# A change to a kernel

A Trainium2 kernel in raw Bass. Each change is traced through the code before it is run; then its result is given, and at the end why.

## The inputs

From the reference program:

~~~python
D_MODEL = 1024
BATCH = 1
SEQ = 256
DEPTH = 1
D_MIX = D_MODEL
D_CONV = D_MIX // 2
CONV_GROUPS = 8
D_GLA = D_MIX - D_CONV
GLA_HEADS = 4
HEAD_V = D_GLA // GLA_HEADS
HEAD_K = HEAD_V // 2
D_GLA_K = GLA_HEADS * HEAD_K
GATE_RANK = 16
GATE_NORMALIZER = 16.0
CHUNK = 64
D_FF = 2816
CONV_WIDTH = 3
EPS = 1e-6
SPLIT_SIZES = (D_CONV, D_CONV, D_CONV,
               D_GLA_K, D_GLA_K, D_GLA, D_GLA,
               GATE_RANK, GATE_RANK)
D_IN = sum(SPLIT_SIZES)
DEPTH_2 = 2
HEAD_DIM = 64
N_HEADS_TOTAL = D_MODEL // HEAD_DIM
N_HEADS_FOX = N_HEADS_TOTAL // 2
N_HEADS_SB = N_HEADS_TOTAL - N_HEADS_FOX
N_HEADS_SWA = N_HEADS_TOTAL
N_KV_SWA = max(1, N_HEADS_SWA // 8)
WINDOW = 128
Q_BLOCK = 128
ROPE_THETA = 500000.0
ROPE_DIM = HEAD_DIM // 4
D_FF_2 = ((8 * D_MODEL // 3 + 127) // 128) * 128
N_EXPERTS = 8
TOP_K = 2
D_FF_EXPERT = 7 * D_MODEL // 2
D_PLE = 256
LN_EPS = 1e-5
N_EVEN = (DEPTH_2 + 1) // 2
N_ODD = DEPTH_2 // 2
DEEPNORM_ALPHA = (2.0 * DEPTH_2) ** 0.25
def setup_inputs(seed=0):
    out = dict(first_inputs(seed))
    for name, value in second_inputs(seed + 1).items():
        if name != "x":
            out[name + "_2"] = value
    return out
def setup_inputs(seed=0):
    import zlib
    import numpy as np
    out = dict(_drawn_inputs(seed))
    spreads = {}
    factors = {'gate_bias_fwd': 3.655, 'gate_bias_bwd': 3.135, 'c_sinks_2': 7.821, 'router_b_2': 6.476}
    for name, (base, spread) in spreads.items():
        noise = np.random.default_rng([zlib.crc32(name.encode()), seed]).standard_normal(out[name].shape)
        drawn = base * np.exp(spread * noise) if base else spread * noise
        out[name] = jnp.asarray(drawn.astype(out[name].dtype))
    for name, factor in factors.items():
        out[name] = (out[name] * factor).astype(out[name].dtype)
    return out
~~~

## The kernel

This version passes the check below. Parts that the changes do not touch are left out, as marked.

~~~python
from contextlib import ExitStack
import concourse.bass as bass
from concourse import mybir
ALU = mybir.AluOpType
ACT = mybir.ActivationFunctionType
F32 = mybir.dt.float32
F32R = mybir.dt.float32r
I32 = mybir.dt.int32
U32 = mybir.dt.uint32
AX_X = mybir.AxisListType.X
P = 128
SEQ, D = 256, 1024
NT = SEQ // P
KD = D // P
# ... lines 15 to 18 left out
GLA_HEADS, HEAD_K, HEAD_V, GLA_CHUNK, RANK = 4, 64, 128, 64, 16
N_GK = GLA_HEADS * HEAD_K
C_GB, C_GC, C_GV, C_Q, C_K, C_V, C_GO, C_LR = 0, 512, 1024, 1536, 1792, 2048, 2560, 3072
D_IN = 3104
# ... lines 23 to 28 left out
FOX_W = N_AB * DH
AB_IN = 6 * FOX_W + N_AB
AB_QA, AB_KA, AB_VA, AB_FA = 0, FOX_W, 2 * FOX_W, 3 * FOX_W
# ... lines 32 to 36 left out
N_EXP, D_EXP, D_PLE = 8, 3584, 256
KE = D_EXP // P
ITEMS = N_EXP + 3
ALPHA = 4.0 ** 0.25
SB_SETS = 3
# ... lines 42 to 48 stand in the diff
        step = min(k, CHUNK // n) if n < NB else CHUNK // NB
        return (n0, n, [(k0, min(step, k - k0), m) for k0 in range(0, k, step)])
    def project(m, k, n):
        return [wide(m, k, n0, min(NB, n - n0)) for n0 in range(0, n, NB)]
    def gated(m):
        out = []
        for n0 in range(0, D_FF, NB):
            n = min(NB, D_FF - n0)
            out += [wide(m, KD, n0, n), wide(m, KD, D_FF + n0, n)]
        return out
    def ple(i):
# ... lines 60 to 66 stand in the diff
        ("ple0", ple(0)),
        ("qkv", project(w["qkv"], KD, SWA_IN)), ("c_out", project(w["c_out"], KD, D)),
        ("moe", []), ("ple1", ple(1)),
# ... lines 70 to 74 left out
def build(nc, a, out, upto="end"):
    weights = dict(
        w_in=a["w_in"][0], w_out=a["w_out"][0], w_up=a["w_up"][0], w_down=a["w_down"][0],
        ab_in=a["ab_w_in_2"][0], ab_out=a["ab_w_out_2"][0], ffn_up=a["ffn_w_gate_up_2"][0],
        ffn_down=a["ffn_w_down_2"][0], qkv=a["c_w_qkv_2"][0], c_out=a["c_w_out_2"][0],
# ... lines 80 to 83 left out
    stop = len(N_STREAM) if upto == "end" else N_STREAM.index(upto) + 1
    plan = weight_plan(weights)[:stop]
    live = set(N_STREAM[:stop])
    phase, chunk0 = {}, {}
    c = b = 0
    for name, blocks in plan:
        phase[name], chunk0[name] = [], c
        for n0, n, pieces in blocks:
            phase[name].append((b, c, n0, n, pieces))
# ... lines 93 to 95 left out
    LOOPS = {"w_in": (3, 2 * NB), "ab_in": (3, 2 * NB), "w_up": (5, NB), "ffn_up": (5, NB)}
    with ExitStack() as ctx:
# ... lines 98 to 118 left out
        def S(name):
            if name not in sems:
                sems[name] = ctx.enter_context(nc.semaphore(name))
            return sems[name]
# ... lines 123 to 143 left out
        route_i = sb("route_i", [P, 4], I32)
# ... lines 145 to 148 left out
        (p0, logd, tmp0, cum, e1, e2, e3, qk0, conv_w, gate_w, dec, ss8) = layout(
            at_phase, ("p0", [P, NT, D_IN], F32), ("logd", [P, NT, NB], F32), ("tmp0", [P, NT, NB], F32),
            ("cum", [P, 4, SEQ], F32), ("e1", [P, 4, SEQ], F32), ("e2", [P, 4, SEQ], F32),
            ("e3", [P, 4, SEQ], F32), ("qk0", [P, 4, SEQ], F32), ("conv_w", [P, 3, D_HALF], F32),
            ("gate_w", [2 * RANK + 1, 2 * N_GK], F32), ("dec", [P, 4, 4], F32), ("ss8", [P, 3, 8], F32))
        o_logd = at_phase + nbytes([P, NT, D_IN])
        (kout, st, lrt) = layout(
            o_logd, ("kout", [P, NT, NB], F32),
            ("st", [P, 2, 2, 2 * NT, P], F32),
            ("lrt", [2 * RANK + 1, SEQ], F32))
# ... lines 159 to 163 left out
        (p1, qk1, pt, stick, mask_fox, neg_head, ct, fbias, lf, cq, smx, mask_sb, keep_sb) = layout(
            at_phase, ("p1", [P, NT, AB_IN], F32), ("qk1", [P, 8, SEQ], F32), ("pt", [P, 2, SCW], F32),
            ("stick", [P, SB_SETS, 2, SCW], F32), ("mask_fox", [P, SCW], F32), ("neg_head", [P, N_AB, P], F32),
            ("ct", [P, SEQ], F32), ("fbias", [P, N_AB], F32), ("lf", [P, 3, NT, N_AB], F32),
            ("cq", [P, NT, N_AB], F32), ("smx", [P, 6, NT, N_AB], F32), ("mask_sb", [P, SCW], F32),
            ("keep_sb", [P, SCW], F32))
# ... lines 170 to 179 left out
        (xn_hi, xn_lo, xg_hi, xg_lo, mh_hi, mh_lo, mg, mh, rw) = layout(
            at_phase, ("xn_hi", [P, NT, D], F32R), ("xn_lo", [P, NT, D], F32R), ("xg_hi", [P, KD, P], F32R),
            ("xg_lo", [P, KD, P], F32R), ("mh_hi", [P, KE, P], F32R), ("mh_lo", [P, KE, P], F32R),
            ("mg", [P, NB], F32), ("mh", [P, 2, NB], F32), ("rw", [P, KD, N_EXP], F32))
# ... lines 184 to 186 left out
        psum = ctx.enter_context(nc.psum_tensor("psum", [P, 8, NB], F32))
        acc = [[psum[:, 2 * s + t, :] for t in range(NT)] for s in range(2)]
        scr = psum[:, 4:8, :]
# ... lines 190 to 206 left out
        def split_loop(eng, name, body, me=None, unroll=False):
            bl = phase[name]
            if name in LOOPS and not unroll:
                trips, _ = LOOPS[name]
                with eng.Fori(0, trips) as i:
# ... lines 212 to 224 left out
        def wait_used(eng, c, r=0):
            eng.wait_ge(S("w_used"), RING + c + RING * r)
        def wait_evacuated(eng, bb, r=0):
            eng.wait_ge(S(f"acc_free{bb % 2}"), bb // 2 + 2 + r)
        def last_block(name):
# ... lines 230 to 239 stand in the diff
                sp.dma_start(x[:, t, :], a["x"][0, t * P:(t + 1) * P, :]).then_inc(S(f"x_landed{t}"), 16)
            def load(k, r, src, nk, n):
# ... lines 242 to 244 left out
            def loads(name, r0=0):
                def body(blocks, r):
                    for _, cc, n0, n, ps in blocks:
                        for i, (k0, nk, m) in enumerate(ps):
# ... lines 249 to 255 stand in the diff
                    k = N_BEFORE_MOE
                    for j in range(MOE_PAIRS):
# ... lines 258 to 268 left out
                with sp.Fori(0, N_EXP) as i:
                    expert(i, i * R_ITEM)
                sp.wait_ge(S("routed"), 1)
                n_items = sp.value_load(route_i[0:1, 3:4], min_val=N_EXP, max_val=ITEMS)
                for j in range(ITEMS - N_EXP):
                    with sp.If(n_items > N_EXP + j):
                        e = sp.value_load(route_i[0:1, j:j + 1], min_val=0, max_val=N_EXP - 1)
                        expert(e, (N_EXP + j) * R_ITEM)
                    sp.end_ifs()
                if "ple1" in live:
                    loads("ple1", n_items * R_ITEM)
# ... lines 280 to 292 left out
        def _(pool):
# ... lines 294 to 312 left out
            pool.dma_start(rb_row[:], a["router_b_2"].broadcast_to([P, N_EXP])).then_inc(S("rb_landed"), 16)
            pool.memset(gate_w[:], 0.0)
# ... lines 315 to 320 left out
            for src, r, cc in (("gate_up_fwd", 0, 0), ("gate_up_bwd", RANK, N_GK)):
                pool.dma_start(gate_w[r:r + RANK, cc:cc + N_GK], a[src][0]).then_inc(S("gate_w_landed"), 16)
            for src, cc in (("gate_bias_fwd", 0), ("gate_bias_bwd", N_GK)):
                pool.dma_start(gate_w[2 * RANK:2 * RANK + 1, cc:cc + N_GK], a[src]).then_inc(S("gate_w_landed"), 16)
# ... lines 325 to 327 left out
            keep(tri_fwd[:], [[1, P]], 0, -1)
            keep(tri_bwd[:], [[-1, P]], 0, 1)
# ... lines 330 to 336 stand in the diff
            ya = y[:, :, 0:D_HALF]
            one(pool.tensor_tensor(gc, gc, gv, ALU.mult))
# ... lines 339 to 344 left out
            for dst, tap in ((ya, 2), (gv, 0), (gc, 1)):
                for t in range(NT):
                    pool.tensor_tensor(dst[:, t, :], dst[:, t, :], conv_w[:, tap, :], ALU.mult)
            one(None)
            one(pool.tensor_tensor(gv, gv, gc, ALU.add))
            one(pool.tensor_tensor(ya, ya, gv, ALU.add))
            pool.tensor_tensor(ya, ya, p0[:, :, C_GB:C_GB + D_HALF], ALU.mult).then_inc(S("ya_ready"), 1)
# ... lines 352 to 357 stand in the diff
                gain_row(3)
            if "ab_in" in live:
                for i in (4, 5):
                    gain_row(i)
                wait_phase_evacuated(pool, "w_down")
# ... lines 363 to 374 left out
            if "ffn_up" in live:
                for i in (6, 7):
                    gain_row(i)
            if "qkv" in live:
# ... lines 379 to 388 left out
                keep(mask_swa[:, P:SCW], [[1, SEQ]], -1, -1, NEG)
                pool.drain().then_inc(S("swa_mask_ready"), 1)
# ... lines 391 to 398 stand in the diff
            for s in range(2):
                act.sem_inc(S(f"acc_free{s}"), 1)
            def copy(o, i, func=ACT.Copy, **kw):
                return act.activation(o, i, func, **kw)
# ... lines 403 to 406 left out
            def round_to(c, r=0):
                while me.chunk < (c if me.looping else min(c, me.cap)):
                    round_chunk(me.chunk, r, CHUNK if me.looping else width[me.chunk])
                    me.chunk += 1
# ... lines 411 to 413 left out
            def operand(m):
                for j in range(4):
                    act.wait_ge(S("t_ready"), 4 * m + j + 1)
                    copy(xt_hi[:, 4 * (j % 2):4 * (j % 2) + 4, (j // 2) * P:(j // 2 + 1) * P],
                         scr[:, j, :].rearrange("p (k n) -> p k n", n=P)).then_inc(S("xt_hi_ready"), 1)
            def evacuate(name, dst):
                def body(blocks, r):
                    for bb, cc, n0, n, ps in blocks:
                        round_to(cc + len(ps) + 2, r)
                        wait_used(act, cc + len(ps), r)
                        for t in range(NT):
                            i = copy(dst[:, t, sl(ncol(name, n0, r), n)], acc[bb % 2][t][:, 0:n])
                        i.then_inc(S(f"acc_free{bb % 2}"), 1)
                split_loop(act, name, body, me)
            def log_sigmoid_tail(o, z):
                copy(o, z, ACT.Abs)
                act.drain()
                copy(o, o, ACT.Exp, scale=-1.0)
                act.drain()
                return copy(o, o, ACT.Ln, bias=1.0)
            def squares(name):
                for bb, cc, n0, n, ps in phase[name]:
                    round_to(cc + len(ps) + 2)
                    wait_used(act, cc + len(ps))
                    for t in range(NT):
                        col = 8 + NT * (n0 // NB) + t
                        copy(y[:, t, n0:n0 + n], acc[bb % 2][t][:, 0:n], ACT.Square, accum_out=stat[:, col:col + 1])
# ... lines 441 to 446 left out
            def pace(name):
                for bb, cc, n0, n, ps in phase[name]:
                    round_to(cc + len(ps) + 2)
# ... lines 450 to 464 stand in the diff
            act.wait_ge(S("cum_rest"), 1)
            copy(e3[:], e3[:], ACT.Exp).then_inc(S("gla_exp"), 1)
# ... lines 467 to 471 left out
            i.then_inc(S("q_half_ready"), 1)
            for t in range(NT):
# ... lines 474 to 480 stand in the diff
            copy(e2[:], psum[:, 0:4, 0:SEQ], ACT.Square).then_inc(S("o_sq"), 1)
            act.wait_ge(S("o_ms"), 1)
            copy(ss8[:, 1, :], ss8[:, 0, :], ACT.Sqrt).then_inc(S("o_root"), 1)
            operand(1)
            squares("w_out")
            root(1)
            def up_conv(blocks, r):
                (bg, cg, n0, n, _), (bv, cv, _, _, _) = blocks
                j, nc_ = n0 // NB, n // P
                end = cv + (cv - cg)
                def middle_tap(h, u, bb):
                    for k in range(nc_):
                        ch = h * KF + 4 * j + k
                        i = copy(u[:, k, :], acc_t(bb % 2, k), scale=cw[:, 1, ch:ch + 1])
                    i.then_inc(S("tap_mid"), 1)
                round_to(cv + 2)
# ... lines 497 to 505 left out
                round_to(end + 2)
# ... lines 507 to 528 left out
            if "ab_in" in live:
# ... lines 530 to 532 left out
                log_sigmoid_tail(lf[:, 1, :, :], lf[:, 0, :, :]).then_inc(S("lf_ln"), 1)
                for g in range(2):
                    for tile in range(4):
                        act.wait_ge(S("ab_t"), 4 * g + tile + 1)
                        copy(qk1[:, 2 * tile:2 * tile + 2, :], scr[:, tile, :].rearrange("p (f n) -> p f n", n=SEQ),
                             scale=DH ** -0.5 if tile < 2 else 1.0).then_inc(S("qk1_ready"), 1)
                softmax(0, s_all, smx)
                def sb_log(g):
                    act.wait_ge(S("sb_z"), g + 1)
                    log_sigmoid_tail(stick[:, g % SB_SETS], sb_banks(g)).then_inc(S("sb_ln"), 1)
# ... lines 543 to 569 left out
            def round_p(i):
                act.wait_ge(S("p_t"), i + 1)
                copy(ppt_hi[:], scr[:, 3, :].rearrange("p (k n) -> p k n", n=SEQ)).then_inc(S("ppt_hi_ready"), 1)
# ... lines 573 to 579 left out
            def ple(i, m, r=0):
                blocks = phase[f"ple{i}"]
                round_to(blocks[0][1] + RING, r)
                for bb, cc, n0, n, ps in blocks[0:2]:
                    wait_used(act, cc + len(ps), r)
                    for t in range(NT):
                        j = copy(p_out[:, t, n0:n0 + n], acc[bb % 2][t])
                    j.then_inc(S(f"acc_free{bb % 2}"), 1)
                operand(m)
                for q, (bb, cc, n0, n, ps) in enumerate(blocks[2:4]):
                    round_to(cc + len(ps) + 2, r)
                    wait_used(act, cc + len(ps), r)
                    for t in range(NT):
                        copy(sig[:, q, t, :], acc[bb % 2][t], ACT.Sigmoid).then_inc(S("sig_ready"), 1)
                    act.drain().then_inc(S(f"acc_free{bb % 2}"), 1)
# ... lines 595 to 615 left out
            def rounds(k0, k1, r):
                for k in range(k0, k1):
                    round_chunk(N_BEFORE_MOE + k, r, item_width(k))
            def take_item(n, k, r):
                act.wait_ge(S("gathered"), 3 * n + 1)
                copy(xg_hi[:], scr[:, 2:4, :].rearrange("p b (k n) -> p (b k) n", n=P)).then_inc(S("xg_hi_ready"), 1)
                rounds(k, k + 2, r)
                act.wait_ge(S("gathered"), 3 * n + 3)
                copy(selt[:], scr[:, 2, 0:SEQ])
                copy(gslot[:], scr[:, 2, SEQ:SEQ + 1]).then_inc(S("selt_ready"), 1)
            def item(i):
                c0, r = N_BEFORE_MOE, i * R_ITEM
                for j in range(MOE_PAIRS):
# ... lines 629 to 632 left out
                    rounds(4 * j + 4, 4 * j + 6, r)
# ... lines 634 to 637 left out
                    rounds(4 * j + 6, 4 * j + 8, r)
# ... lines 639 to 643 left out
                for n in range(2):
                    end = MOE_UP_CHUNKS + len(MOE_DOWN) * (n + 1)
                    rounds(k, end + 2, r)
# ... lines 647 to 649 left out
                        .then_inc(S("ys_hi_ready"), 1)
                take_item(i + 1, k, r)
            if "moe" in live:
# ... lines 653 to 663 stand in the diff
                        item(i)
                    act.end_ifs()
                me.cap = N_STATIC
                root(7)
            if "ple1" in live:
                me.chunk += RING
                ple(1, 10, n_items * R_ITEM)
        @block.vector
        def _(dve):
            me = Place()
            dve.sem_inc(S("lo_ready"), RING)
            TT, STT, TS = dve.tensor_tensor, dve.scalar_tensor_tensor, dve.tensor_scalar
            used_rows = [0]
            def split_chunk(k, r, n):
                dve.wait_ge(S("hi_ready"), k + 1 + RING * r)
                TT(w_lo[:, k % RING, 0:n], w_raw[:, k % RING, 0:n], w_hi[:, k % RING, 0:n].bitcast(F32), ALU.subtract)\
                    .then_inc(S("lo_ready"), 1)
            def round_to(c, r=0):
                while me.chunk < (c if me.looping else min(c, me.cap)):
                    split_chunk(me.chunk, r, CHUNK if me.looping else width[me.chunk])
                    me.chunk += 1
            def operand(m):
                for j in range(4):
                    dve.wait_ge(S("xt_hi_ready"), 4 * m + j + 1)
                    o = (slice(None), slice(4 * (j % 2), 4 * (j % 2) + 4), slice((j // 2) * P, (j // 2 + 1) * P))
                    TT(xt_lo[o], scr[:, j, :].rearrange("p (k n) -> p k n", n=P), xt_hi[o].bitcast(F32), ALU.subtract)\
# ... lines 690 to 709 left out
            def rms_after(n, i, name, done):
# ... lines 711 to 715 left out
                for t in range(NT):
                    for bb, _, n0, w_, _ in phase[name]:
                        k = STT(y[:, t, n0:n0 + w_], acc[bb % 2][t], stat[:, 4 + t:5 + t], g[:, n0:n0 + w_], ALU.mult, ALU.mult)
                        if t == NT - 1:
                            k.then_inc(S(f"acc_free{bb % 2}"), 1)
# ... lines 721 to 731 left out
            def follow_add(name):
                for bb, cc, n0, n, ps in phase[name]:
                    round_to(cc + len(ps) + 2)
                    wait_used(dve, cc + len(ps))
                    add_half(n0 // NB, lambda t: acc[bb % 2][t])
                    dve.sem_inc(S(f"acc_free{bb % 2}"), 1)
            def layer_norm(n, i, src=x):
# ... lines 739 to 742 left out
                TS(stat[:, 0:2], stat[:, 9:12:2], LN_EPS, None, ALU.add)
                inverse_root(n)
                g, b_ = row(i), row(i + 1)
                for t in range(NT):
                    STT(x[:, t, :], src[:, t, :], stat[:, 8 + 2 * t:9 + 2 * t], g, ALU.subtract, ALU.mult)
                    dve.drain()
                    STT(x[:, t, :], x[:, t, :], stat[:, 4 + t:5 + t], b_, ALU.mult, ALU.add)
                    dve.drain().then_inc(S("t_source"), 1)
                dve.sem_inc(S("gain_used"), 2)
            def follow(name):
                def body(blocks, r):
                    for bb, cc, n0, n, ps in blocks:
# ... lines 755 to 768 stand in the diff
            dve.drain().then_inc(S("cum_ready"), 1)
            chunks = lambda t: t.rearrange("p f (c n) -> p f c n", n=GLA_CHUNK)
            for d, last in ((0, GLA_CHUNK - 1), (1, 0)):
                for f in (2 * d, 2 * d + 1):
                    v = chunks(cum[:])[:, f, :, :]
                    i = TT(chunks(e3[:])[:, f, :, :], v[:, :, last:last + 1].broadcast_to([P, 4, GLA_CHUNK]), v, ALU.subtract)
# ... lines 775 to 780 left out
            for n, (e, q) in enumerate(((e1, 0), (e2, 2), (e3, 2))):
                dve.wait_ge(S("gla_exp"), n + 1)
                for d in range(2):
                    i = TT(e[:, 2 * d:2 * d + 2, :], e[:, 2 * d:2 * d + 2, :], qk0[:, q:q + 2, :], ALU.mult)
# ... lines 785 to 808 left out
            TS(ss8[:, 0, :], ss8[:, 2, :], 1.0 / HEAD_V, RMS_EPS, ALU.mult, ALU.add).then_inc(S("o_ms"), 1)
# ... lines 810 to 831 left out
            rms_after(1, 1, "w_out", "x_tile")
            def up_conv(blocks, r):
                (bg, cg, n0, n, _), (bv, cv, _, _, _) = blocks
                j, nc_ = n0 // NB, n // P
                def outer_taps(h, u, bb):
# ... lines 837 to 843 left out
                    dve.sem_inc(S(f"acc_free{bb % 2}"), 1)
# ... lines 845 to 853 left out
            def split_h(q, j, nc_):
                dve.wait_ge(S("ht_hi_ready"), q + 1)
                o = (slice(None), slice(4 * j, 4 * j + nc_))
                TT(ht_lo[o], uv[:, 0:nc_, :], ht_hi[o].bitcast(F32), ALU.subtract).then_inc(S("ht_ready"), 1)
# ... lines 858 to 904 left out
            if "ab_in" in live:
                operand(3)
                follow("ab_in")
                wait_phase_evacuated(dve, "ab_in")
# ... lines 909 to 921 left out
                wide = lambda m: m[:].unsqueeze(1).broadcast_to([P, 2, SCW])
# ... lines 923 to 951 left out
            def up_gated(blocks, r):
# ... lines 953 to 958 left out
                TT(uv[:, 0:nc_, :], ug[:, 0:nc_, :], acc_tall(bv % 2, nc_), ALU.mult).then_inc(S(f"acc_free{bv % 2}"), 1)
# ... lines 960 to 987 left out
            if "qkv" in live:
# ... lines 989 to 991 left out
                wait_phase_evacuated(dve, "qkv")
# ... lines 993 to 1019 left out
            def splits(k0, k1, r):
                for k in range(k0, k1):
                    split_chunk(N_BEFORE_MOE + k, r, item_width(k))
            def select(n):
                for t in range(NT):
                    dve.tensor_copy(cur[:, t:t + 1], slotc[:, bass.ds(n + t * ITEMS, 1)])
                    dve.tensor_copy(cur[:, 2 + t:3 + t], combc[:, bass.ds(n + t * ITEMS, 1)])
                dve.drain()
                for t in range(NT):
                    TS(sel[:, t, :], slot_row[:], cur[:, t:t + 1], None, ALU.is_equal)
                dve.drain().then_inc(S("sel_ready"), 1)
            def take_item(n, k, r):
                dve.wait_ge(S("gathered"), 3 * n + 2)
                dve.tensor_copy(xg_lo[:], scr[:, 0:2, :].rearrange("p b (k n) -> p (b k) n", n=P)).then_inc(S("xg_ready"), 1)
                splits(k, k + 2, r)
            def item(i):
                c0, r = N_BEFORE_MOE, i * R_ITEM
                for j in range(MOE_PAIRS):
# ... lines 1038 to 1044 left out
                    TT(mh[:, j % 2, :], mg[:], psum[:, 2 * (j % 2) + 1, :], ALU.mult).then_inc(S("mh_ready"), 1)
# ... lines 1046 to 1063 left out
                take_item(i + 1, k, r)
                dve.drain()
            def lo_h(i, j):
                dve.wait_ge(S("mh_hi_ready"), MOE_PAIRS * i + j + 1)
                TT(mh_lo[:, 4 * j:4 * j + 4, :], psum[:, 6 + j % 2, :].rearrange("p (k n) -> p k n", n=P),
                   mh_hi[:, 4 * j:4 * j + 4, :].bitcast(F32), ALU.subtract).then_inc(S("mh_split"), 1)
            tok = lambda c, w=N_EXP: route[:, c:c + NT * w].rearrange("p (t e) -> p t e", e=w)
# ... lines 1071 to 1075 left out
            cnt, over, over_before, pick, tmp8, eid8, one8 = (row8(k) for k in range(7))
            eidf = route[:, 226:230]
            cur = route[:, 230:234]
            idxf = route[:, 234:250].rearrange("p (t e) -> p t e", e=8)
            if "moe" in live:
                operand(9)
                dve.wait_ge(S("xn_hi_ready"), 1)
                TT(xn_lo[:], x[:], xn_hi[:].bitcast(F32), ALU.subtract)
                TS(y[:], x[:], ALPHA, None, ALU.mult)
                dve.memset(slotc[:, NT * ITEMS:], 0.0)
                dve.sem_inc(S("y_added"), 2)
                dve.memset(one8, 1.0)
                dve.tensor_copy(eid8, slot_row[:, 0:N_EXP])
# ... lines 1089 to 1094 stand in the diff
                for t in range(NT):
                    dve.max(top8[:, t, :], logits[:, t, :])
                dve.drain()
                TT(gap.unsqueeze(2), top8[:, :, 1:2], top8[:, :, 0:1], ALU.subtract)
# ... lines 1099 to 1103 left out
                for k, hot in ((0, hot1), (1, hot2)):
                    TT(hot, eid8.unsqueeze(1).broadcast_to([P, NT, N_EXP]), idxf[:, :, k:k + 1].broadcast_to([P, NT, N_EXP]),
                       ALU.is_equal)
                dve.drain()
                TT(selm, hot1, hot2, ALU.add)
                dve.drain().then_inc(S("chosen"), 1)
                dve.wait_ge(S("top_exp"), 1)
                TS(g2, gap_e, 1.0, None, ALU.add)
# ... lines 1112 to 1114 left out
                TT(g2, g1, gap_e, ALU.mult)
                dve.drain()
                for hot, g in ((hot1, g1), (hot2, g2)):
                    TT(hot, hot, g.unsqueeze(2).broadcast_to([P, NT, N_EXP]), ALU.mult)
                dve.drain()
                TT(comb, hot1, hot2, ALU.add)
                dve.wait_ge(S("ranks"), 1)
                TS(rank1, scr[:, 1, 0:NT * N_EXP].rearrange("p (t e) -> p t e", e=N_EXP), 1.0, None, ALU.add)
                dve.tensor_copy(cnt, scr[:, 1, 16:24])
                dve.drain()
# ... lines 1125 to 1139 stand in the diff
                    TT(pick, pick, over, ALU.mult)
                    dve.drain()
                    TT(tmp8, pick, eid8, ALU.mult)
                    dve.drain()
                    dve.reduce_sum(eidf[:, k:k + 1], tmp8, AX_X)
                    for src, dst in ((rank1, sc), (comb, cc_)):
                        TT(hot1, src, pick.unsqueeze(1).broadcast_to([P, NT, N_EXP]), ALU.mult)
                        dve.drain()
                        dve.reduce_sum(dst[:, :, N_EXP + k], hot1, AX_X)
# ... lines 1149 to 1160 stand in the diff
                    dve.end_ifs()
                me.cap = N_STATIC
                for t in range(NT):
# ... lines 1164 to 1166 left out
            if "ple1" in live:
                r = n_items * R_ITEM
# ... lines 1169 to 1171 left out
        def _(pe):
            pe.sem_inc(S("w_used"), RING)
            mm = pe.matmul
            def products(bl, r, hi, lo, r4=None, used=None):
                bb, cc, n0, n, ps = bl
                ra = 0 if r4 is not None else r
                rc = r if r4 is None else r4
                pe.wait_ge(S(f"acc_free{bb % 2}"), bb // 2 + 1 + ra)
                kmax = ps[-1][0] + ps[-1][1] - 1
                for i, (k0, nk, _) in enumerate(ps):
                    slot = (cc + i) % RING
                    pe.wait_ge(S("lo_ready"), RING + cc + i + 1 + RING * rc)
# ... lines 1184 to 1195 left out
            def products_t(bl, r):
                bb, cc, n0, n, ps = bl
                pe.wait_ge(S(f"acc_free{bb % 2}"), bb // 2 + 1 + r)
                for i, (k0, nk, _) in enumerate(ps):
                    slot = (cc + i) % RING
                    pe.wait_ge(S("lo_ready"), RING + cc + i + 1 + RING * r)
                    for kk in range(nk):
                        k = k0 + kk
                        for c_ in range(n // P):
                            cols = slice(kk * n + c_ * P, kk * n + (c_ + 1) * P)
                            o = acc_t(bb % 2, c_)
                            mm(o, w_hi[:, slot, cols], xt_hi[:, k, :], start=(k == 0 and c_ % 2 == 0), stop=False,
                               skip_group_check=True)
                            mm(o, w_hi[:, slot, cols], xt_lo[:, k, :], start=False, stop=False, skip_group_check=True)
                            m = mm(o, w_lo[:, slot, cols], xt_hi[:, k, :], start=False, stop=(k == KD - 1),
                                   skip_group_check=True)
                    m.then_inc(S("w_used"), 1)
            xh = lambda k, t: xt_hi[:, k, t * P:(t + 1) * P]
            xl = lambda k, t: xt_lo[:, k, t * P:(t + 1) * P]
            hh = lambda k, t: ht_hi[:, k, t * P:(t + 1) * P]
            hl = lambda k, t: ht_lo[:, k, t * P:(t + 1) * P]
            def turn(o, i):
                return pe.transpose(o, i, ident[:])
            def operand(m, src):
                if m == 0:
                    pe.wait_ge(S("ident_ready"), 1)
                for t in range(NT):
                    pe.wait_ge(S("t_source"), NT * m + t + 1)
                    for g in range(2):
                        for k in range(4):
                            i = turn(scr[:, 2 * t + g, k * P:(k + 1) * P], src[:, t, (4 * g + k) * P:(4 * g + k + 1) * P])
                        i.then_inc(S("t_ready"), 1)
                pe.wait_ge(S("xt_ready"), 4 * (m + 1))
# ... lines 1229 to 1251 stand in the diff
                for t in range(NT):
                    o = (g % 2) * SEQ + t * P
# ... lines 1254 to 1259 stand in the diff
                for h in range(GLA_HEADS):
                    lane = slice(HEAD_K * (h % 2), HEAD_K * (h % 2 + 1))
# ... lines 1262 to 1267 left out
            for t in range(NT):
                for g in range(4):
                    i = turn(scr[:, 3 * t, g * P:(g + 1) * P], e3[:, g, t * P:(t + 1) * P])
                i.then_inc(S("kout_t"), 1)
            pe.wait_ge(S("kout_ready"), 2)
            for g in range(4):
                for c_ in ((0, 1, 2) if g < 2 else (3, 2, 1)):
                    lane = slice(GLA_CHUNK * (c_ % 2), GLA_CHUNK * (c_ % 2 + 1))
                    for hp in range(2):
                        h = 2 * (g % 2) + hp
                        i = mm(kv_place(g, c_)[HEAD_K * hp:HEAD_K * (hp + 1), :],
                               kout[lane, c_ // 2, g * P + hp * HEAD_K:g * P + (hp + 1) * HEAD_K],
                               p0[lane, c_ // 2, C_V + h * HEAD_V:C_V + (h + 1) * HEAD_V], start=True, stop=True)
# ... lines 1281 to 1303 left out
            if "w_up" in live:
                pe.wait_ge(S("cw_landed"), 16)
                wait_phase_evacuated(pe, "w_out")
# ... lines 1307 to 1312 left out
            if "w_down" in live:
                project("w_down", hh, hl, lambda k0: pe.wait_ge(S("ht_ready"), k0 // 4 + 1))
            def scores(q, queries, keys):
                for h in range(8):
                    if q or h >= 4:
                        pe.wait_ge(S("at_s"), 8 * q + h - 3 if h >= 4 else 8 * q)
                    b_ = scr[:, h % 4, :]
# ... lines 1320 to 1324 left out
            def attend(q, probs, values, pt_):
# ... lines 1326 to 1333 left out
                for h in range(8):
# ... lines 1335 to 1337 left out
                    for k in range(3):
                        i = turn(psum[:, h % 2, k * P:(k + 1) * P], probs[:, h, k * P:(k + 1) * P])
                    i.then_inc(S("at_t"), 1)
                    if h:
# ... lines 1342 to 1350 stand in the diff
                mm(psum[:, 0, N_AB:2 * N_AB], ones[:], l0, start=True, stop=False)
                mm(psum[:, 0, N_AB:2 * N_AB], tri_incl[:], l1, start=False, stop=True)
# ... lines 1353 to 1371 stand in the diff
                turn_qk(1, AB_QS, AB_KS)
                def breaks(g):
# ... lines 1374 to 1390 left out
                def weigh(g):
                    pe.wait_ge(S("sb_a"), g + 1)
                    for u in range(2):
                        h = 2 * g + u
                        o = slice(h * DH, (h + 1) * DH)
                        v = lambda t: p1[:, t, AB_VS + h * DH:AB_VS + (h + 1) * DH]
# ... lines 1397 to 1429 left out
            if "ffn_down" in live:
                project("ffn_down", hh, hl, lambda k0: pe.wait_ge(S("ht_ready"), KP + k0 // 4 + 1))
# ... lines 1432 to 1530 left out
            if "moe" in live:
                operand(9, x)
                pe.wait_ge(S("rw_landed"), 16)
                for t in range(NT):
                    for k in range(KD):
                        for q, part in enumerate((xt_hi, xt_lo)):
                            m = mm(scr[:, 0, t * N_EXP:(t + 1) * N_EXP], part[:, k, t * P:(t + 1) * P].bitcast(F32), rw[:, k, :],
                                   start=(k == 0 and q == 0), stop=(k == KD - 1 and q == 1))
# ... lines 1539 to 1541 left out
                sm = lambda t: route[:, 80 + 8 * t:88 + 8 * t]
                mm(scr[:, 1, 0:8], tri_excl[:], sm(0), start=True, stop=True)
                mm(scr[:, 1, 8:16], ones[:], sm(0), start=True, stop=False)
# ... lines 1545 to 1557 stand in the diff
                    pe.end_ifs()
            if "ple1" in live:
                pe.wait_ge(S("y_added"), 2 * n_items + 2)
                ple(1, 10, n_items * R_ITEM)
_INS = ["x", "norm_mix_pre", "norm_mix_post", "norm_ffn_pre", "norm_ffn_post", "w_in", "conv_a", "gate_up_fwd",
        "gate_bias_fwd", "gate_up_bwd", "gate_bias_bwd", "gla_head_norm", "w_out", "w_up", "conv_ffn", "w_down",
        "p_2", "ln_mix_g_2", "ln_mix_b_2", "ln_ffn_g_2", "ln_ffn_b_2", "ab_w_in_2", "ab_b_f_2", "ab_w_out_2",
        "c_w_qkv_2", "c_sinks_2", "c_w_out_2", "ffn_w_gate_up_2", "ffn_w_down_2", "router_w_2", "router_b_2",
        "moe_w_gate_up_2", "moe_w_down_2", "ple_w_gate_2", "ple_w_proj_2"]
UPTO = "end"
def kernel(**inputs):
# ... lines 1569 to 1581 left out
    out = nc.dram_tensor("out", (1, SEQ, D), F32, kind="ExternalOutput").ap()
# ... lines 1583 to 1585 left out
~~~

## The check

Each version is built for the chip and then run in the instruction-level simulator with its race detector on. The run must end, and the outputs must be finite and agree with the reference within bounds. A version can fail by a data race, a semaphore race, a deadlock, NaN or inf, wrong values, a read of memory that it has not written, or a refusal by the build. The simulator fills memory that was never written with NaN and refuses most reads of bytes that still belong to an earlier tile. The race detector takes semaphore waits and drains, with what follows from them, as order. Queue order serves between TensorE's matmuls and transposes, except in the row-tile case below; on another engine it does not order a compute instruction's write after an earlier compute instruction's read, whatever the distance. It also counts as data races, when nothing orders them, two engines on one PSUM bank and 32-partition quadrant, reads included; two matmuls from different row tiles of one tiling mode into one bank and quadrant; and two Pool instructions in which different Q7 cores both read or both write the same 16 partitions, the cores being counted from each operand's start partition. A wait on an engine's compute instruction covers its earlier compute instructions. Most reads of SBUF or PSUM bytes last written under another tensor's name are refused, padding included.

## Change 1, to the kernel above

~~~diff
--- before.py
+++ after.py
@@ -42,7 +42,7 @@
 SCW = 3 * P
 NEG = -1.0e30
 DECAY = 1.0 / 16.0
-N_STREAM = ["w_in", "w_out", "w_up", "w_down", "ab_in", "ab_out", "ffn_up", "ffn_down", "ple0", "qkv", "c_out",
+N_STREAM = ["w_lr", "w_in", "w_out", "w_up", "w_down", "ab_in", "ab_out", "ffn_up", "ffn_down", "ple0", "qkv", "c_out",
             "moe", "ple1"]
 def weight_plan(w):
     def wide(m, k, n0, n):
@@ -60,7 +60,8 @@
         return [wide(w["ple_proj"][i], D_PLE // P, n0, NB) for n0 in range(0, D, NB)] + \
             [wide(w["ple_gate"][i], KD, n0, NB) for n0 in range(0, D, NB)]
     return [
-        ("w_in", project(w["w_in"], KD, D_IN)), ("w_out", project(w["w_out"], KD, D)),
+        ("w_lr", [wide(w["w_in"], KD, C_LR, 2 * RANK)]),
+        ("w_in", project(w["w_in"], KD, C_LR)), ("w_out", project(w["w_out"], KD, D)),
         ("w_up", gated(w["w_up"])), ("w_down", project(w["w_down"], KF, D)),
         ("ab_in", project(w["ab_in"], KD, AB_IN)), ("ab_out", project(w["ab_out"], KD, D)),
         ("ffn_up", gated(w["ffn_up"])), ("ffn_down", project(w["ffn_down"], KF, D)),
@@ -230,10 +231,8 @@
             return phase[name][-1][0]
         def wait_phase_evacuated(eng, name):
             wait_evacuated(eng, last_block(name))
-            wait_evacuated(eng, last_block(name) - 1)
-        def end_chunk(name):
-            _, cc, _, _, ps = phase[name][-1]
-            return cc + len(ps)
+            if len(phase[name]) > 1:
+                wait_evacuated(eng, last_block(name) - 1)
         @block.sync
         def _(sp):
             for t in range(NT):
@@ -249,7 +248,7 @@
                             load(cc + i, r + r0, m[k0 * P:(k0 + nk) * P, sl(ncol(name, n0, r), n)]
                                  .rearrange("(k p) n -> p k n", p=P), nk, n)
                 split_loop(sp, name, body)
-            for name in N_STREAM[:min(stop, 11)]:
+            for name in N_STREAM[:min(stop, N_STREAM.index("moe"))]:
                 loads(name)
             if "moe" in live:
                 def expert(e, r):
@@ -330,7 +329,7 @@
             keep(tri_fwd[:, GLA_CHUNK:P], [[0, P - GLA_CHUNK]], -GLA_CHUNK, 1)
             keep(tri_bwd[:, 0:GLA_CHUNK], [[0, GLA_CHUNK]], GLA_CHUNK - 1, -1)
             pool.drain().then_inc(S("tri_ready"), 1)
-            for bb in (0, 1, 2):
+            for bb in (1, 2, 3):
                 wait_evacuated(pool, bb)
             pool.wait_ge(S("conv_w_landed"), 16)
             gc, gv = p0[:, :, C_GC:C_GC + D_HALF], p0[:, :, C_GV:C_GV + D_HALF]
@@ -352,6 +351,7 @@
             if "w_up" in live:
                 pool.wait_ge(S("t_source"), 2 * NT)
                 pool.dma_start(cw_rows[:], a["conv_ffn"][0].rearrange("j (k p) -> k j p", p=P)).then_inc(S("cw_landed"), 16)
+                pool.dma_start(rw[:], a["router_w_2"][0].rearrange("(k p) e -> p k e", p=P)).then_inc(S("rw_landed"), 16)
                 pool.dma_start(pn[:], a["p_2"][0, 0].rearrange("(t p) n -> p t n", p=P)).then_inc(S("p_landed"), 16)
             gain_row(2)
             if "w_up" in live:
@@ -391,8 +391,6 @@
             if "moe" in live:
                 for i in (10, 11):
                     gain_row(i)
-                wait_phase_evacuated(pool, "c_out")
-                pool.dma_start(rw[:], a["router_w_2"][0].rearrange("(k p) e -> p k e", p=P)).then_inc(S("rw_landed"), 16)
         @block.scalar
         def _(act):
             me = Place()
@@ -450,15 +448,16 @@
             squares_x(lambda t: act.wait_ge(S(f"x_landed{t}"), 16))
             root(0)
             operand(0)
-            round_to(2)
+            evacuate("w_lr", p0)
+            act.wait_ge(S("lr_t"), 1)
+            copy(lrt[0:2 * RANK, :], scr[0:2 * RANK, 0, 0:SEQ])\
+                .then_inc(S("lrt_ready"), 1)
+            act.wait_ge(S("gate_pre"), 1)
+            log_sigmoid_tail(tmp0[:], scr[:, 2:4, :]).then_inc(S("gate_ln"), 1)
             evacuate("w_in", p0)
-            act.wait_ge(S("lr_t"), 1)
-            copy(lrt[0:2 * RANK, :], scr[0:2 * RANK, 0, 0:SEQ]).then_inc(S("lrt_ready"), 1)
             act.wait_ge(S("qk_t"), 1)
             copy(qk0[:, 0:2, :], scr[:, 1, :].rearrange("p (f n) -> p f n", n=SEQ), scale=HEAD_K ** -0.5)
             copy(qk0[:, 2:4, :], scr[:, 2, :].rearrange("p (f n) -> p f n", n=SEQ)).then_inc(S("qk0_ready"), 1)
-            act.wait_ge(S("gate_pre"), 1)
-            log_sigmoid_tail(tmp0[:], psum[:, 0:2, :]).then_inc(S("gate_ln"), 1)
             act.wait_ge(S("cum_ready"), 1)
             copy(e1[:], cum[:], ACT.Exp).then_inc(S("gla_exp"), 1)
             copy(e2[:], cum[:], ACT.Exp, scale=-1.0).then_inc(S("gla_exp"), 1)
@@ -474,7 +473,6 @@
                 act.wait_ge(S("kout_t"), t + 1)
                 copy(kout[:, t, :], scr[:, 3 * t, :]).then_inc(S("kout_ready"), 1)
             go = p0[:, :, C_GO:C_GO + D_HALF]
-            wait_evacuated(act, 5)
             copy(go, go, ACT.Silu).then_inc(S("go_ready"), 1)
             act.wait_ge(S("gla_o"), NT)
             act.wait_ge(S("e2_free"), 1)
@@ -653,11 +651,11 @@
                 operand(9)
                 copy(xn_hi[:], x[:]).then_inc(S("xn_hi_ready"), 1)
                 round_p(1)
+                rounds(0, 2, 0)
                 act.wait_ge(S("top_gap"), 1)
                 copy(route[:, 142:144], route[:, 140:142], ACT.Exp).then_inc(S("top_exp"), 1)
-                act.wait_ge(S("routed"), 1)
+                act.wait_ge(S("counted"), 1)
                 n_items = act.value_load(route_i[0:1, 3:4], min_val=N_EXP, max_val=ITEMS)
-                rounds(0, 2, 0)
                 take_item(0, 2, 0)
                 with act.Fori(0, ITEMS) as i:
                     with act.If(i < n_items):
@@ -755,14 +753,14 @@
                         round_to(cc + len(ps) + 2, r)
                 split_loop(dve, name, body, me)
             rms_before(0, 0)
+            dve.memset(lrt[2 * RANK:2 * RANK + 1, :], 1.0).then_inc(S("lrt_ones"), 1)
             operand(0)
-            round_to(2)
+            follow("w_lr")
+            dve.wait_ge(S("gate_ln"), 1)
+            STT(logd[:], scr[:, 2:4, :], 0.0, tmp0[:], ALU.min, ALU.subtract).then_inc(S("logd_ready"), 1)
             follow("w_in")
             wait_phase_evacuated(dve, "w_in")
             dve.memset(q_half[:], 0.0).then_inc(S("q_half_zero"), 1)
-            dve.memset(lrt[2 * RANK:2 * RANK + 1, :], 1.0).then_inc(S("lrt_ones"), 1)
-            dve.wait_ge(S("gate_ln"), 1)
-            STT(logd[:], psum[:, 0:2, :], 0.0, tmp0[:], ALU.min, ALU.subtract).then_inc(S("logd_ready"), 1)
             dve.wait_ge(S("cum_t"), 1)
             cum_ps = psum[:, 2:4, :].rearrange("p b (f n) -> p (b f) n", n=SEQ)
             dve.tensor_copy(cum[:], cum_ps)
@@ -1089,6 +1087,7 @@
                 dve.wait_ge(S("logits"), 1)
                 dve.wait_ge(S("rb_landed"), 16)
                 split_p(1)
+                splits(0, 2, 0)
                 TT(logits, scr[:, 0, 0:NT * N_EXP].rearrange("p (t e) -> p t e", e=N_EXP),
                    rb_row[:].unsqueeze(1).broadcast_to([P, NT, N_EXP]), ALU.add)
                 dve.drain()
@@ -1125,15 +1124,16 @@
                 TT(rank1, rank1, selm, ALU.mult)
                 TS(over, cnt, float(P), None, ALU.is_gt)
                 dve.drain()
-                dve.tensor_tensor_scan(over_before, one8, over, 0.0, ALU.mult, ALU.add)
                 sc, cc_ = (v.rearrange("p (t i) -> p t i", i=ITEMS) for v in (slotc[:, 0:NT * ITEMS], combc[:, 0:NT * ITEMS]))
                 TS(sc[:, :, 0:N_EXP], rank1, -1.0, None, ALU.add)
                 dve.tensor_copy(cc_[:, :, 0:N_EXP], comb)
-                dve.drain()
+                dve.tensor_tensor_scan(over_before, one8, over, 0.0, ALU.mult, ALU.add)
+                dve.reduce_sum(eidf[:, 3:4], over, AX_X)
+                dve.drain()
+                select(0)
+                TS(route_i[:, 3:4], eidf[:, 3:4], float(N_EXP), None, ALU.add).then_inc(S("counted"), 1)
                 TT(over_before, over_before, over, ALU.subtract)
-                dve.reduce_sum(eidf[:, 3:4], over, AX_X)
-                dve.drain()
-                TS(eidf[:, 3:4], eidf[:, 3:4], float(N_EXP), None, ALU.add)
+                take_item(0, 2, 0)
                 for k in range(ITEMS - N_EXP):
                     TS(pick, over_before, float(k), None, ALU.is_equal)
                     dve.drain()
@@ -1149,12 +1149,9 @@
                         dve.drain()
                     TS(sc[:, :, N_EXP + k], sc[:, :, N_EXP + k], -1.0 - P, None, ALU.add)
                     dve.drain()
-                dve.tensor_copy(route_i[:], eidf)
+                dve.tensor_copy(route_i[:, 0:3], eidf[:, 0:3])
                 dve.drain().then_inc(S("routed"), 1)
                 n_items = dve.value_load(route_i[0:1, 3:4], min_val=N_EXP, max_val=ITEMS)
-                select(0)
-                splits(0, 2, 0)
-                take_item(0, 2, 0)
                 with dve.Fori(0, ITEMS) as i:
                     with dve.If(i < n_items):
                         item(i)
@@ -1229,23 +1226,19 @@
             def project(name, hi, lo, used=None):
                 split_loop(pe, name, lambda blocks, r: [products(b_, r, hi, lo, used=used) for b_ in blocks])
             operand(0, y)
-            project("w_in", xh, xl)
-            wait_evacuated(pe, 6)
-            wait_evacuated(pe, 5)
+            project("w_lr", xh, xl)
+            wait_phase_evacuated(pe, "w_lr")
             for t in range(NT):
                 i = turn(scr[0:2 * RANK, 0, t * P:(t + 1) * P], p0[:, t, C_LR:C_LR + 2 * RANK])
             i.then_inc(S("lr_t"), 1)
-            for f in range(4):
-                for t in range(NT):
-                    i = turn(scr[:, 1 + f // 2, (f % 2) * SEQ + t * P:(f % 2) * SEQ + (t + 1) * P],
-                             p0[:, t, C_Q + f * P:C_Q + (f + 1) * P])
-            i.then_inc(S("qk_t"), 1)
             pe.wait_ge(S("lrt_ready"), 1)
             pe.wait_ge(S("lrt_ones"), 1)
             pe.wait_ge(S("gate_w_landed"), 64)
             for t in range(NT):
-                i = mm(psum[:, t, :], lrt[:, t * P:(t + 1) * P], gate_w[:], start=True, stop=True)
+                i = mm(scr[:, 2 + t, :], lrt[:, t * P:(t + 1) * P], gate_w[:], start=True, stop=True)
             i.then_inc(S("gate_pre"), 1)
+            project("w_in", xh, xl)
+            wait_phase_evacuated(pe, "w_in")
             pe.wait_ge(S("logd_ready"), 1)
             pe.wait_ge(S("tri_ready"), 1)
             for g in range(4):
@@ -1254,6 +1247,11 @@
                     i = mm(psum[:, 2 + g // 2, o:o + P], logd[:, t, g * P:(g + 1) * P], (tri_fwd if g < 2 else tri_bwd)[:],
                            start=True, stop=True)
             i.then_inc(S("cum_t"), 1)
+            for f in range(4):
+                for t in range(NT):
+                    i = turn(scr[:, 1 + f // 2, (f % 2) * SEQ + t * P:(f % 2) * SEQ + (t + 1) * P],
+                             p0[:, t, C_Q + f * P:C_Q + (f + 1) * P])
+            i.then_inc(S("qk_t"), 1)
             pe.wait_ge(S("q_in"), 1)
             pe.wait_ge(S("k_in"), 1)
             for d in range(2):
@@ -1342,9 +1340,18 @@
                         pv(h - 1)
                 pv(7).then_inc(S("at_o"), 1)
             if "ab_in" in live:
+                def turn_qk(g, cq_, ck_):
+                    for tile in range(4):
+                        for f in range(2):
+                            for t in range(NT):
+                                c_ = (cq_ if tile < 2 else ck_) + (2 * (tile % 2) + f) * P
+                                i = turn(scr[:, tile, f * SEQ + t * P:f * SEQ + (t + 1) * P], p1[:, t, c_:c_ + P])
+                        i.then_inc(S("ab_t"), 1)
+                    pe.wait_ge(S("qk1_ready"), 4 * (g + 1))
                 operand(3, x)
                 project("ab_in", xh, xl)
                 wait_phase_evacuated(pe, "ab_in")
+                turn_qk(0, AB_QA, AB_KA)
                 pe.wait_ge(S("lf_ready"), 1)
                 l0, l1 = lf[:, 2, 0, :], lf[:, 2, 1, :]
                 mm(psum[:, 0, 0:N_AB], tri_incl[:], l0, start=True, stop=True)
@@ -1353,19 +1360,10 @@
                 mm(psum[0:N_AB, 1, 0:P], l0, tri_incl[:], start=True, stop=True)
                 mm(psum[0:N_AB, 1, P:SEQ], l0, ones[:], start=True, stop=False)
                 mm(psum[0:N_AB, 1, P:SEQ], l1, tri_incl[:], start=False, stop=True).then_inc(S("lf_cum"), 1)
-                def turn_qk(g, cq_, ck_):
-                    for tile in range(4):
-                        for f in range(2):
-                            for t in range(NT):
-                                c_ = (cq_ if tile < 2 else ck_) + (2 * (tile % 2) + f) * P
-                                i = turn(scr[:, tile, f * SEQ + t * P:f * SEQ + (t + 1) * P], p1[:, t, c_:c_ + P])
-                        i.then_inc(S("ab_t"), 1)
-                    pe.wait_ge(S("qk1_ready"), 4 * (g + 1))
                 def qh(h):
                     return qk1[DH * (h % 2):DH * (h % 2 + 1), h // 2, :]
                 def kh(h):
                     return qk1[DH * (h % 2):DH * (h % 2 + 1), 4 + h // 2, :]
-                turn_qk(0, AB_QA, AB_KA)
                 pe.wait_ge(S("fox_cum_ready"), 1)
                 scores(0, qh, kh)
                 pe.wait_ge(S("at_s"), 8)
@@ -1545,13 +1543,13 @@
                 mm(scr[:, 1, 8:16], tri_excl[:], sm(1), start=False, stop=True)
                 mm(scr[:, 1, 16:24], ones[:], sm(0), start=True, stop=False)
                 mm(scr[:, 1, 16:24], ones[:], sm(1), start=False, stop=True).then_inc(S("ranks"), 1)
-                pe.wait_ge(S("routed"), 1)
-                n_items = pe.value_load(route_i[0:1, 3:4], min_val=N_EXP, max_val=ITEMS)
                 pe.wait_ge(S("sel_ready"), 1)
                 pe.wait_ge(S("ppt_ready"), 2)
                 gather(xn_hi, 6)
                 gather(xn_lo, 4)
                 turn_sel(0)
+                pe.wait_ge(S("counted"), 1)
+                n_items = pe.value_load(route_i[0:1, 3:4], min_val=N_EXP, max_val=ITEMS)
                 with pe.Fori(0, ITEMS) as i:
                     with pe.If(i < n_items):
                         item(i)
~~~

### Trace

1. Hunks in order.
- `N_STREAM` gains "w_lr" at the front. `weight_plan` makes it one block (n0=3072, n=32), and "w_in" shrinks to six blocks.
- `wait_phase_evacuated` skips its second wait for a one-block phase. `end_chunk` goes.
- The SP load list ends at `N_STREAM.index("moe")`.
- Pool waits for blocks 1, 2, 3. The `rw` DMA moves from after c_out to the w_up set-up.
- ACT and DVE: w_lr, `lrt`, gate and `logd` come before w_in. The gate moves to `scr[:, 2:4]` (banks 6, 7). `wait_evacuated(act, 5)` goes.
- MoE: new semaphore "counted", first rounds and splits earlier, `select(0)` and `take_item(0, 2, 0)` before the overflow loop.
- PE: gate before w_in, q/k turns after `cum_t`, `turn_qk(0, ...)` before the `lf` products, `value_load` after the first gather.

2. Block numbers. w_lr is block 0 and w_in is blocks 1 to 6, so w_out still starts at block 7. acc_free0 starts at 1, reaches 2 after w_lr, and reaches 5 after blocks 2, 4, 6. acc_free1 reaches 4 after blocks 1, 3, 5. `wait_phase_evacuated("w_in")` asks acc_free0 ≥ 6//2+2 = 5 and acc_free1 ≥ 5//2+2 = 4. For w_lr it asks acc_free0 ≥ 2. All are met exactly.

3. Does the loop keep its lookahead? Chunk 0 is w_lr and w_in begins at chunk 1. `round_to(0+1+2)` leaves `me.chunk` at 3, which is the start of w_in plus 2, as `round_to(2)` gave before. A trip advances RING chunks, and PE waits acc_free1 ≥ 1+r for block 1 and acc_free0 ≥ 2+r for block 2. Trip 0 sees 1 and 2. The last trip looks two chunks past w_in into w_out, whose pieces are full CHUNK width. `split_loop`'s handling of an empty tail is in left-out lines.

4. Pool reads C_GB, C_GC and C_GV, columns 0 to 1535. Those are now blocks 1, 2, 3, and the waits name them. The SP bound was 11 and is now index("moe") = 12, so c_out is still loaded.

5. Early gate. `operand` on PE ends with `pe.wait_ge(S("xt_ready"), 4 * (m + 1))`, so banks 4 to 7 are free. The low-rank turns go to bank 4, and ACT copies them into `lrt`. PE waits lrt_ready, lrt_ones and gate_w_landed, then writes banks 6 and 7 with K=33. ACT reads them after gate_pre, and DVE reads them after gate_ln, so the two readers never meet. w_in meanwhile writes banks 0 to 3. Does a cycle arise? DVE stops at gate_ln having split chunks 0 to 2, and PE needs only chunk 0 before gate_pre, so the chain moves.

6. `lrt` lies at o_logd + 4096 + 8192, which is the start of `e1`. `e1` is written only after cum_ready, which follows cum_t, issued on PE after the gate product. The bytes are then free.

7. q/k turns write banks 5 and 6. Bank 6 was read by the `logd` STT, and PE waits logd_ready. Cum products use banks 2 and 3, evacuated by step 2. For the dropped `wait_evacuated(act, 5)`: ACT's Silu comes after its wait on qk_t, and PE raises that only after waiting for all w_in evacuations. That closes it through a semaphore.

8. `rw` early. Its offset in the MoE layout is 59392, to 59648. In the first layout conv_w spans 53504 to 59648, so its last 256 bytes are shared. Pool read conv_w before `one(None)`, ahead of this DMA. The attention layout ends near 55520, below `rw`. The feed-forward and sliding-window layouts are left out, so later overwriting cannot be settled here.

9. `turn_qk(0, ...)` early fills banks 4 to 7 after `operand(3)`'s release. ACT computes lf_ln first and then serves ab_t, and the lf products use banks 0 and 1. No printed wait on that path needs PE's lf products.

10. "counted". DVE drains after `reduce_sum(eidf[:, 3:4], ...)`, and `select(0)` drains again. The TS then writes route_i column 3 and increments. ACT and PE load column 3 after it. The later copy writes only columns 0:3, so these bytes do not meet. SP still waits for routed.

11. `select(0)` reads columns 0 and 11 of slotc and combc, written before the drain. Its sel_ready lets PE gather into banks 6, 7 and then 4, 5. DVE's bank-5 reads of rank1 and cnt came before drains, and ppt_ready ≥ 2 covers bank 6/7 readers. DVE's wait gathered ≥ 2 can be met without later DVE work, so there is no deadlock.

12. Is `over_before` still ordered? The old lines were `TT(over_before, over_before, over, ALU.subtract)`, `dve.reduce_sum(...)`, `dve.drain()`, a TS on eidf, and then the loop. The new lines are the same TT, then `take_item(0, 2, 0)`, then `TS(pick, over_before, float(k), None, ALU.is_equal)` with k = 0. The drain now stands before the TT.
`take_item` holds a wait on gathered ≥ 2, a `tensor_copy` into xg_lo, and two `split_chunk` calls that wait on hi_ready. It has no drain.

13. Could those waits carry order back from the TT? Gathered 1 and 2 follow sel_ready and ppt_ready, both raised before the TT. The hi_ready counts for item chunks 2 and 3 come from ACT after gathered ≥ 1. What `round_chunk` waits on is left out, but the DVE increments before the TT include the earlier splits. The only DVE increments after it in this stretch are xg_ready and the new lo_ready ones. Chunk 2's hi_ready cannot need its own split, and chunk 3 has no reason to need it on a ring. The TT itself raises nothing, so no path leads from it to the TS.

14. Does queue order serve? The Trainium skill's VectorE page says the pipeline flush does not make a same-engine read-after-write safe. It also reports that one intervening DVE op removed the stale read on the chip, so silicon values would likely be right with three ops between. The check counts waits and drains as order, and every printed dependent DVE pair nearby has a drain. The pair over route's `over_before` columns is unordered by that rule.

15. Weighing. Banks, block counts, loop phase and semaphore thresholds work out. The unordered write and read of `over_before` is on every schedule. The `rw` placement is only possible trouble. The forecast is a data race on DVE in the overflow loop's first trip. The remaining doubt is whether distance on the queue is accepted for a read after a write.

Verdict before the run: it fails with a data race (chance of passing: 30 in 100).

### Result

The version failed with a data race.

~~~text
RaceCondition: Single-core race (core 0)
READ(route_68) without proper synchronization with prior op WRITE(route_68) which is DVE instruction #542, but this READ is only synchronized with DVE instructions through #541.
Prior Instruction I-4145 : DVE TensorTensor out=[dt.float32@route_68_set+186:[[256, 128], [1, 8]]] in=[dt.float32@route_68_set+186:[[256, 128], [1, 8]], dt.float32@route_68_set+178:[[256, 128], [1, 8]]] op=AluOpType.subtract 
Current Instruction I-4152 : DVE TensorScalarPtr out=[dt.float32@route_68_set+194:[[256, 128], [1, 8]]] in=[dt.float32@route_68_set+186:[[256, 128], [1, 8]], 0] op0=AluOpType.is_equal reverse0=False op1=AluOpType.bypass reverse1=False apply_transpose=False is_tensor_scalar_addr=False is_scalar_tensor_tensor=False is_tensor_tensor_scan=False negate_second_output=False 
~~~

## Trying a fix

Steps 12 to 14 found it: I-4145, DVE #542, is the subtract into `over_before` (`route` column 186). I-4152 reads it for `pick` at column 194, synchronised only through #541. A drain after the subtract supplies the missing order.

~~~diff
--- before.py
+++ after.py
@@ -1134,4 +1134,5 @@
                 TS(route_i[:, 3:4], eidf[:, 3:4], float(N_EXP), None, ALU.add).then_inc(S("counted"), 1)
                 TT(over_before, over_before, over, ALU.subtract)
+                dve.drain()
                 take_item(0, 2, 0)
                 for k in range(ITEMS - N_EXP):
~~~

The drain stands between the subtract and every later read of `over_before`, so the first trip's `TS(pick, ...)` is ordered. It adds no semaphore count, no bytes and no wait on another engine, and the early `select(0)` and `take_item` stay. The other dependent pairs printed in the overflow loop already have drains. Left-out lines may hide a later fault, with `rw` and the earlier item start as candidates, but the run reached past the logits. Chance of passing: 87 in 100.

The patched version passed the check.

The run confirms that the added `dve.drain()` orders the subtraction before the first `TS(pick, ...)`, and that no second fault lay behind it in the simulator; the patched version was not run on a chip. The patch cures the fault with real order. A drain between `take_item` and the loop would also lie between the pair.

## Why change 1 failed

The rule comes from the check: on DVE, only waits and drains, with what follows from them, order a read after a write. Before the change, `dve.reduce_sum(eidf[:, 3:4], over, AX_X)` and a `dve.drain()` followed the subtraction, and that drain ordered it before the loop.

On a chip, three datapath ops lie between the pair. The Trainium skill's VectorE page reports that a semaphore or one intervening DVE op removed the stale read, so likely only the checker objects. That is a measurement, not a guarantee, and was not run here.

The trace in hindsight. The forecast before the run was right. Steps 12 to 14 decided it, and they hold. The recounts agree: acc_free0 reaches 5 and acc_free1 4, `lrt` coincides with `e1` at o_logd + 12288, `rw` spans 59392 to 59648, and the attention layout ends at 55520.

Step 3's loop tail, step 8's unseen layouts and step 13's `round_chunk` waits rested on left-out lines. The patched version keeps the early `rw` load, the early gate and the `counted` hand-off. Its pass settles those doubts for the simulator only.

To carry over. When work is hoisted into a chain of dependent DVE instructions, find for each write the drain, or the wait on an increment by that write or by a later DVE compute instruction, that still lies between it and its next DVE reader. Waits inside the hoisted code help only if they follow from an increment at or after that write.
